# A change to a kernel

A Trainium2 kernel in Tile. Each change is traced through the code before it is run; then its result is given, and at the end why.

## The inputs

From the reference program:

~~~python
D_MODEL = 2048
BATCH = 1
SEQ = 256
DEPTH = 1
ATTN_WIDTH = D_MODEL // 2
CONV_WIDTH = D_MODEL - ATTN_WIDTH
HEAD_DIM = 128
N_HEADS = ATTN_WIDTH // HEAD_DIM
IN_COLS = 3 * ATTN_WIDTH + 2 * CONV_WIDTH
BLOCK = 256
TOP_BLOCKS = 3
Q_CHUNK = 16
CONV_K = 31
N_BUCKETS = 32
MAX_DISTANCE = 128
N_GROUPS = 4
EXPERTS_PER_GROUP = 8
N_EXPERTS = N_GROUPS * EXPERTS_PER_GROUP
EXPERT_TOP_K = 2
D_EXPERT = 256
PLE_DIM = 256
ALPHA = (2 * DEPTH) ** 0.25
BETA = (8 * DEPTH) ** -0.25
LN_EPS = 1e-5
kernel_name = "hymba_moba_conformer_hmoe_deepnorm"
_drawn_inputs = setup_inputs
def setup_inputs(seed: int = 0) -> dict:
    key = jax.random.key(seed)
    ks = jax.random.split(key, 24)
    f32 = jnp.float32
    nrm = lambda k, shape, s: jax.random.normal(k, shape, f32) * s
    return {
        "x": nrm(ks[0], (BATCH, SEQ, D_MODEL), 1.0),
        "p": nrm(ks[1], (DEPTH, BATCH, SEQ, PLE_DIM), 1.0),
        "w_in": nrm(ks[2], (DEPTH, D_MODEL, IN_COLS), D_MODEL ** -0.5),
        "conv_w": nrm(ks[3], (DEPTH, CONV_K, CONV_WIDTH), CONV_K ** -0.5),
        "conv_b": nrm(ks[4], (DEPTH, CONV_WIDTH), 0.02),
        "conv_ln_g": 1.0 + nrm(ks[5], (DEPTH, CONV_WIDTH), 0.02),
        "conv_ln_b": nrm(ks[6], (DEPTH, CONV_WIDTH), 0.02),
        "w_out": nrm(ks[7], (DEPTH, ATTN_WIDTH + CONV_WIDTH, D_MODEL), BETA * D_MODEL ** -0.5),
        "rel_bias": nrm(ks[8], (N_BUCKETS, N_HEADS), 0.5),
        "ln1_g": 1.0 + nrm(ks[9], (DEPTH, D_MODEL), 0.02),
        "ln1_b": nrm(ks[10], (DEPTH, D_MODEL), 0.02),
        "router_g_w": nrm(ks[11], (DEPTH, D_MODEL, N_GROUPS), D_MODEL ** -0.5),
        "router_g_b": nrm(ks[12], (DEPTH, N_GROUPS), 0.01),
        "router_e_w": nrm(ks[13], (DEPTH, D_MODEL, N_EXPERTS), D_MODEL ** -0.5),
        "router_e_b": nrm(ks[14], (DEPTH, N_EXPERTS), 0.01),
        "expert_w_gu": nrm(ks[15], (DEPTH, N_EXPERTS, D_MODEL, 2 * D_EXPERT), D_MODEL ** -0.5),
        "expert_w_down": nrm(ks[16], (DEPTH, N_EXPERTS, D_EXPERT, D_MODEL), BETA * D_EXPERT ** -0.5),
        "ln2_g": 1.0 + nrm(ks[17], (DEPTH, D_MODEL), 0.02),
        "ln2_b": nrm(ks[18], (DEPTH, D_MODEL), 0.02),
        "ple_w": nrm(ks[19], (DEPTH, PLE_DIM, D_MODEL), 0.5 * PLE_DIM ** -0.5),
        "ple_gate_w": nrm(ks[20], (DEPTH, D_MODEL, D_MODEL), D_MODEL ** -0.5),
    }
def setup_inputs(seed=0):
    import zlib
    import numpy as np
    out = dict(_drawn_inputs(seed))
    spreads = {}
    factors = {'conv_b': 3.532,
     'conv_ln_g': 6.003,
     'conv_ln_b': 5.896,
     'router_g_b': 6.491,
     'router_e_b': 5.383,
     'ln2_g': 2.909,
     'ln2_b': 2.928}
    for name, (base, spread) in spreads.items():
        noise = np.random.default_rng([zlib.crc32(name.encode()), seed]).standard_normal(out[name].shape)
        drawn = base * np.exp(spread * noise) if base else spread * noise
        out[name] = __import__('jax').numpy.asarray(drawn.astype(out[name].dtype))
    for name, factor in factors.items():
        out[name] = (out[name] * factor).astype(out[name].dtype)
    return out
~~~

## The kernel

This version passes the check below. Parts that the changes do not touch are left out, as marked.

~~~python
# ... lines 1 to 4 stand in the diff
from concourse import mybir
from concourse._compat import with_exitstack
F32 = mybir.dt.float32
F32R = mybir.dt.float32r
I32 = mybir.dt.int32
AF = mybir.ActivationFunctionType
ALU = mybir.AluOpType
AX = mybir.AxisListType
SP = mybir.EngineType.SP
P = 128
T = 256
NT = 2
D = 2048
KT = D // P
NH = 8
CT = 8
CONV_K = 31
NE = 32
EPG = 8
NG = 4
CH = 512
NCH = D // CH
NB = 32
# ... lines 28 to 37 stand in the diff
    nf = np.maximum(n, me).astype(np.float32)
    large = me + (np.log(nf / np.float32(me)) / np.log(128 / me) * (NB - me)).astype(np.int32)
    large = np.minimum(large, NB - 1)
    return np.where(n < me, n, large)
def _constants():
    cols, where = [], {}
    def put(name, a):
        full = np.zeros((P, a.shape[1]), np.float32)
        full[: a.shape[0]] = a
        where[name] = (sum(c.shape[1] for c in cols), a.shape[1])
# ... lines 48 to 56 stand in the diff
    put("iota", np.tile(np.arange(P), (P, 1)))
    put("descg", np.tile(NG - np.arange(NG), (P, 1)))
    put("desce", np.tile(NE - np.arange(NE), (P, 1)))
    e = np.arange(NE)
    st = np.isin(e, STATIC)
    kmul = np.where(st, 0, NE)
    kadd = np.where(st, -1 - e, NE - 1 - e)
    put("kmul", np.tile(kmul, (P, 1)))
    put("kadd", np.tile(kadd, (P, 1)))
# ... lines 66 to 71 stand in the diff
    oh[_t5_bucket(dist), i] = (dist >= 0)
    oh[NB] = dist < 0
# ... lines 74 to 111 stand in the diff
        return t
# ... lines 113 to 121 stand in the diff
        PE.matmul(o, lh, rh, start=start, stop=False)
        PE.matmul(o, lh, rl, start=False, stop=False)
        PE.matmul(o, ll, rh, start=False, stop=stop)
    def rstd_of(var, r, tmp):
        ACT.activation(r, var, AF.Sqrt, bias=epsc, scale=1.0)
        DVE.reciprocal(r, r)
        DVE.tensor_scalar(tmp, var, EPS, None, op0=ALU.add)
        DVE.tensor_tensor(tmp, tmp, r, op=ALU.mult)
        DVE.tensor_tensor(tmp, tmp, r, op=ALU.mult)
# ... lines 131 to 173 stand in the diff
                kt = hf * 8 + k
                a, b = X(kt)
                mm3(o, wh[:, k * P:(k + 1) * P], wl[:, k * P:(k + 1) * P], a, b, kt == 0, kt == KT - 1)
        return o
    ypad = CONV_K - 1
    yall = ap.tile([P, CT, T], F32, tag="yall", name="yall")
# ... lines 180 to 198 stand in the diff
                wh, wl = wsplit(w[:, hf * 1024:(hf + 1) * 1024], f"wsv{c}{g}{hf}")
                for k in range(2):
                    kt = g * 4 + hf * 2 + k
                    a, b = X(kt)
                    for t in range(NT):
                        ts_ = slice(t * P, (t + 1) * P)
                        rh, rl = wh[:, k * CH:(k + 1) * CH], wl[:, k * CH:(k + 1) * CH]
# ... lines 206 to 237 stand in the diff
        DVE.scalar_tensor_tensor(pr[:, 0:P], s[:, 0:P], SCALE, biasn[:, h, P:T], op0=ALU.mult, op1=ALU.add)
        DVE.scalar_tensor_tensor(pr[:, P:], s[:, P:P + T], SCALE, biasn[:, h], op0=ALU.mult, op1=ALU.add)
        nm = ap.tile([P, 2], F32, tag="nm", bufs=2, name=f"nm{h}")
        DVE.tensor_reduce(nm[:, 0:1], pr[:, 0:P], axis=AX.X, op=ALU.max, negate=True)
        DVE.tensor_reduce(nm[:, 1:2], pr[:, P:], axis=AX.X, op=ALU.max, negate=True)
        sm = ap.tile([P, 2], F32, tag="sm", bufs=2, name=f"sm{h}")
        ACT.activation(pr[:, 0:P], pr[:, 0:P], AF.Exp, bias=nm[:, 0:1], accum_out=sm[:, 0:1])
        ACT.activation(pr[:, P:], pr[:, P:], AF.Exp, bias=nm[:, 1:2], accum_out=sm[:, 1:2])
# ... lines 246 to 274 stand in the diff
                wh, wl = wsplit(w[:, hf * 1024:(hf + 1) * 1024], f"wso{c}{g}{hf}")
                for k in range(2):
                    kt = g * 4 + hf * 2 + k
                    first = gi == 0 and hf == 0 and k == 0
                    last = gi == 3 and hf == 1 and k == 1
                    for t in range(NT):
                        ts_ = slice(t * P, (t + 1) * P)
                        rh, rl = wh[:, k * CH:(k + 1) * CH], wl[:, k * CH:(k + 1) * CH]
                        mm3(o[t], mixh[kt][:, ts_], mixl[kt][:, ts_], rh, rl, first, last)
        for t in range(NT):
            cs = slice(c * CH, (c + 1) * CH)
# ... lines 286 to 331 stand in the diff
    DVE.tensor_copy(lg, lps)
    G_ = lg[:, :, 0:NG]
    E_ = lg[:, :, NG:]
    def rt(name, n, pool=None):
        return (pool or bp).tile([P, NT, n], F32, name=name)
    def bc(a, n):
        return a.to_broadcast([P, NT, n])
    def cb(name, n):
        return C(name).unsqueeze(1).to_broadcast([P, NT, n])
    def first_max(src, desc, n, name):
        m = rt(f"{name}m", 1)
        DVE.tensor_reduce(m, src, axis=AX.X, op=ALU.max)
        q = rt(f"{name}q", n)
        DVE.tensor_tensor(q, src, bc(m, n), op=ALU.is_equal)
        DVE.tensor_tensor(q, q, cb(desc, n), op=ALU.mult)
        mq = rt(f"{name}mq", 1)
        DVE.tensor_reduce(mq, q, axis=AX.X, op=ALU.max)
        oh = rt(f"{name}oh", n)
        DVE.tensor_tensor(oh, q, bc(mq, n), op=ALU.is_equal)
# ... lines 351 to 353 left out
    DVE.tensor_tensor(gd, G_, bc(gm, NG), op=ALU.subtract)
    ACT.activation(gd, gd, AF.Exp)
    pg_ = rt("pg_", 1)
    DVE.tensor_reduce(pg_, gd, axis=AX.X, op=ALU.add)
# ... lines 358 to 367 left out
    DVE.tensor_tensor(el2, el2, el, op=ALU.add)
    m2, oh2 = first_max(el2, "desce", NE, "f")
    rr = rt("rr", 1)
    DVE.tensor_tensor(rr, m2, m1, op=ALU.subtract)
    ACT.activation(rr, rr, AF.Exp)
    den = rt("den", 1)
    DVE.tensor_scalar(den, rr, 1.0, None, op0=ALU.add)
    DVE.tensor_tensor(den, den, pg_, op=ALU.mult)
# ... lines 376 to 378 left out
    DVE.tensor_tensor(c2, c1, rr, op=ALU.mult)
    Aas = rt("Aas", NE)
    DVE.tensor_tensor(Aas, oh1, oh2, op=ALU.add)
    comb = rt("comb", NE, rp)
    cmb2 = rt("cmb2", NE)
# ... lines 384 to 395 stand in the diff
    krow = bp.tile([NE, NE], F32, name="krow")
    DVE.tensor_tensor(krow, cnt[:NE, 0:NE], C("kmul")[:NE], op=ALU.mult)
    DVE.tensor_tensor(krow, krow, C("kadd")[:NE], op=ALU.add)
    kcol = bp.tile([NE, 1], F32, name="kcol")
    DVE.tensor_scalar(kcol, cnt[:NE, 64:65], C("kmulc")[:NE], C("kaddc")[:NE], op0=ALU.mult, op1=ALU.add)
    kgt = bp.tile([NE, NE], F32, name="kgt")
    DVE.tensor_scalar(kgt, krow, kcol, None, op0=ALU.is_gt)
    rank = bp.tile([NE, 1], F32, name="rank")
# ... lines 404 to 410 stand in the diff
    pm = rt("pm", NE)
# ... lines 412 to 424 stand in the diff
    sc = rp.tile([P, 2, NT, NE], F32, name="sc")
    DVE.tensor_copy(sc, srt)
    poss = sc[:, 0]
    combs = sc[:, 1]
    for t in range(NT):
# ... lines 430 to 510 stand in the diff
                for t in range(NT):
                    for hx in (hh, hl):
                        PE.matmul(xp[:, k].rearrange("p (b s) -> p b s", b=2),
                                  hx[t][:, kt * P:(kt + 1) * P], S[:, t, :, :P],
                                  start=i == 0, stop=i == 3)
                        i += 1
            xs = cp.tile([P, 2, T], F32, tag="XT", bufs=10, name=f"XT{name}{q}")
            if q % 2:
                ACT.copy(xs, xp)
# ... lines 520 to 630 stand in the diff
                        ts_ = slice(t * P, (t + 1) * P)
                        rh, rl = wh[:, k * CH:(k + 1) * CH], wl[:, k * CH:(k + 1) * CH]
                        mm3(o[t], h2h[:, kt, ts_], h2l[:, kt, ts_], rh, rl, kt == 0, kt == KT - 1)
# ... lines 634 to 642 stand in the diff
    a = {k: np.asarray(v) for k, v in i.items()}
    xx = a["x"][0]
    w = a["w_in"][0]
    d = {}
    d["xT"] = f(xx.T.reshape(2, 8, P, T).transpose(0, 2, 1, 3).reshape(2, P, D))
    d["x"] = f(xx)
    sm = np.zeros((P, _SN), np.float32)
    def put(name, v):
        o, n = _SW[name]
        sm[:v.shape[0], o:o + n] = v.reshape(v.shape[0], n)
    put("convw", a["conv_w"][0].T.reshape(CT, P, CONV_K).transpose(1, 0, 2))
# ... lines 654 to 656 left out
    rw = np.concatenate([a["router_g_w"][0], a["router_e_w"][0]], 1)
# ... lines 658 to 674 left out
def kernel(**inputs):
# ... lines 676 to 680 left out
    for name, a in _layout(inputs).items():
        arrays[f"in_{name}_dram"] = a
        args.append(nc.dram_tensor(f"in_{name}_dram", a.shape, mybir.dt.from_np(a.dtype), kind="ExternalInput").ap())
# ... lines 684 to 688 left out
~~~

## The check

Each version is built for the chip and then run in the instruction-level simulator with its race detector on. The run must end, and the outputs must be finite and agree with the reference within bounds. A version can fail by a data race, a semaphore race, a deadlock, NaN or inf, wrong values, a read of memory that it has not written, or a refusal by the build. The simulator fills memory that was never written with NaN and refuses most reads of bytes that still belong to an earlier tile. Tile gives a tile its slot at its first write; tiles of one tag take their slots in the order in which the code first writes them, while other ready work may be reordered; a deadlock over slots is found when the kernel is built.

## Change 1, to the kernel above

~~~diff
--- before.py
+++ after.py
@@ -1,4 +1,4 @@
-from contextlib import ExitStack
+from contextlib import ExitStack, contextmanager
 import numpy as np
 import concourse.bass as bass
 import concourse.tile as tile
@@ -28,10 +28,14 @@
 EPS = 1e-5
 ALPHA = 2.0 ** 0.25
 SCALE = P ** -0.5
-RING = 4
+RING = 6
 STATIC = (0,)
 N_DENSE = 3
-CAPS = {128: (3, 7), 64: (7, 15), 32: (15, 31)}
+BLOCKS = (((15, 32), (3, 128)), ((7, 64), (19, 32)), ((4, 128), (9, 64)),
+          ((23, 32), (5, 128)), ((11, 64), (6, 128)), ((13, 64), (27, 32)))
+SIDE_FROM, SIDE_EVERY = 6, 6
+CONV_LATE = 600
+CNORM_AT = 5
 def _t5_bucket(n):
     n = np.maximum(n, 0)
     me = NB // 2
@@ -48,9 +52,7 @@
         cols.append(full)
     p = np.arange(P)
     put("ident", np.eye(P))
-    put("anti", np.eye(P)[::-1])
     put("ones", np.ones((P, P)))
-    put("avg", np.full((P, P), 1.0 / (CT * P)))
     put("tri", (p[:, None] < p[None, :]).astype(np.float32))
     put("st64", (p[:, None] % 64 == np.arange(64)[None]).astype(np.float32))
     put("st32", (p[:, None] % 32 == np.arange(32)[None]).astype(np.float32))
@@ -66,6 +68,8 @@
     put("kmulc", kmul[:, None])
     put("kaddc", kadd[:, None])
     put("ecol", e[:, None])
+    put("anti", np.eye(P)[::-1])
+    put("avg", np.full((P, P), 1.0 / (CT * P)))
     i = np.arange(384)
     dist = 255 - i
     oh = np.zeros((NB + 1, 384), np.float32)
@@ -74,38 +78,50 @@
     put("bucket", oh)
     return np.concatenate(cols, 1).astype(np.float32), where
 _CONST, _CW = _constants()
-_SMALLS = (("convw", CT * CONV_K), ("convb", CT), ("clng", CT), ("clnb", CT),
-           ("rw", KT * 36), ("rb", 1), ("relb", NH), ("pT", 2 * T))
+_CE = _CW["anti"][0]
+_SMALLS = (("convw", CT * CONV_K), ("convb", CT), ("clng", CT), ("clnb", CT), ("relb", NH),
+           ("rw", KT * 36), ("rb", 1), ("pT", 2 * T))
 _SW, _o = {}, 0
 for _n, _s in _SMALLS:
     _SW[_n] = (_o, _s)
     _o += _s
 _SN = _o
+_SE = _SW["rw"][0]
 @with_exitstack
 def tile_trunk(ctx, tc, xT, x, smalls, consts, win_m, win_v, wout, lnrows,
                gu, dn, plew, wgate, out):
     nc = tc.nc
     PE, ACT, DVE, POOL = nc.tensor, nc.scalar, nc.vector, nc.gpsimd
+    @contextmanager
+    def later(off):
+        p = tc.cur_priority
+        tc.cur_priority = p + off
+        yield
+        tc.cur_priority = p
     base = ctx.enter_context(tc.tile_pool(name="base", bufs=1))
     ringp = ctx.enter_context(tc.tile_pool(name="ring", bufs=RING))
-    wsp = ctx.enter_context(tc.tile_pool(name="ws", bufs=2))
-    ps = ctx.enter_context(tc.tile_pool(name="ps", bufs=4, space=bass.MemoryType.PSUM))
+    ps = ctx.enter_context(tc.tile_pool(name="ps", bufs=1, space=bass.MemoryType.PSUM))
     dram = ctx.enter_context(tc.tile_pool(name="dram", bufs=1, space=bass.MemoryType.DRAM))
-    cst = base.tile([P, _CONST.shape[1]], F32, name="cst")
-    sml = base.tile([P, _SN], F32, name="sml")
+    rp = ctx.enter_context(tc.tile_pool(name="rp", bufs=1, side="right"))
+    NC1 = _CE
+    cst = base.tile([P, NC1], F32, name="cst")
     z = [base.tile([P, D], F32, name=f"z{t}") for t in range(NT)]
+    epsc = base.tile([P, 1], F32, name="epsc")
+    DVE.memset(epsc, EPS)
+    stM, stA, stB, stW = ExitStack(), ExitStack(), ExitStack(), ExitStack()
+    mp = stM.enter_context(tc.tile_pool(name="mp", bufs=1, side="right"))
+    wsp = stW.enter_context(tc.tile_pool(name="ws", bufs=2))
+    ap = stA.enter_context(tc.tile_pool(name="ap", bufs=1))
+    cst2 = ap.tile([P, _CONST.shape[1] - NC1], F32, name="cst2")
+    sml = ap.tile([P, _SE], F32, name="sml")
     def C(name):
         o, n = _CW[name]
-        return cst[:, o:o + n]
+        return cst[:, o:o + n] if o < NC1 else cst2[:, o - NC1:o - NC1 + n]
     def S_(name):
         o, n = _SW[name]
         return sml[:, o:o + n]
-    epsc = base.tile([P, 1], F32, name="epsc")
-    DVE.memset(epsc, EPS)
-    def acc(shape, name):
-        return ps.tile(shape, F32, tag="a", name=name)
-    def aux(shape, name):
-        return ps.tile(shape, F32, tag="b", name=name)
+    def pst(shape, name, tag):
+        return ps.tile(shape, F32, tag=tag, bufs={"g": 4, "d": 2, "x": 2}[tag], name=name)
     def load(src, name):
         t = ringp.tile([P, D], F32, tag="ring", name=name)
         nc.sync.dma_start(t, src)
@@ -113,9 +129,11 @@
     def split(src, h, l):
         ACT.copy(h, src)
         DVE.tensor_tensor(l, src, h.bitcast(F32), op=ALU.subtract)
-    def wsplit(src, name):
-        h = wsp.tile([P, D // 2], F32R, tag="wh", name=f"{name}h")
-        l = wsp.tile([P, D // 2], F32R, tag="wl", name=f"{name}l")
+    def wsplit(src, name, pool=None):
+        n = src.shape[-1]
+        pool = pool or wsp
+        h = pool.tile([P, n], F32R, tag="wh", bufs=2, name=f"{name}h")
+        l = pool.tile([P, n], F32R, tag="wl", bufs=2, name=f"{name}l")
         split(src, h, l)
         return h, l
     def mm3(o, lh, ll, rh, rl, start, stop):
@@ -131,43 +149,19 @@
         DVE.tensor_scalar(tmp, tmp, -0.5, 1.5, op0=ALU.mult, op1=ALU.add)
         DVE.tensor_tensor(r, r, tmp, op=ALU.mult)
     xstage = [load(xT[i], f"xT{i}") for i in range(2)]
-    nc.sync.dma_start(sml, smalls)
-    nc.sync.dma_start(cst, consts)
-    stB = ExitStack()
-    stM = ExitStack()
-    stA = ExitStack()
-    rp = ctx.enter_context(tc.tile_pool(name="rp", bufs=1, side="right"))
-    mp = stM.enter_context(tc.tile_pool(name="mp", bufs=1))
-    ap = stA.enter_context(tc.tile_pool(name="ap", bufs=1))
     xh = [ap.tile([P, 8, T], F32R, name=f"xh{i}") for i in range(2)]
     xl = [ap.tile([P, 8, T], F32R, name=f"xl{i}") for i in range(2)]
     for i in range(2):
-        split(xstage[i].rearrange("p (k t) -> p k t", k=8), xh[i], xl[i])
+        for q in range(4):
+            qs = slice(2 * q, 2 * q + 2)
+            split(xstage[i].rearrange("p (k t) -> p k t", k=8)[:, qs], xh[i][:, qs], xl[i][:, qs])
     def X(kt):
         return xh[kt // 8][:, kt % 8], xl[kt // 8][:, kt % 8]
     mixh = [mp.tile([P, T], F32R, name=f"mixh{i}") for i in range(KT)]
     mixl = [mp.tile([P, T], F32R, name=f"mixl{i}") for i in range(KT)]
-    relm = ap.tile([NB + 1, NH], F32, name="relm")
-    DVE.memset(relm, -1e30)
-    DVE.tensor_copy(relm[:NB], S_("relb")[:NB])
-    wps = aux([P, CH], "wps")
-    PE.matmul(wps[:NH, :384], relm, C("bucket")[:NB + 1], start=True, stop=True)
-    wsb = ap.tile([NH, 384], F32, name="wsb")
-    ACT.copy(wsb, wps[:NH, :384])
-    wdr = dram.tile([NH, 384], F32, name="wdr")
-    nc.gpsimd.dma_start(wdr, wsb)
-    hank = ap.tile([P, NH, T], F32, tag="yall", name="hank")
-    wap = wdr[:]
-    nc.gpsimd.dma_start(
-        hank, bass.AP(tensor=wap.tensor, offset=wap.offset, ap=[[1, P], [384, NH], [1, T]]))
-    biasn = ap.tile([P, NH, T], F32, name="biasn")
-    for i in range(4):
-        fp = aux([P, 2, T], f"flip{i}")
-        PE.matmul(fp, C("anti"), hank[:, 2 * i:2 * i + 2], start=True, stop=True)
-        ACT.copy(biasn[:, 2 * i:2 * i + 2], fp)
     def projT(m, name):
         w = load(win_m[m], f"w{name}")
-        o = acc([P, CH], f"p{name}")[:, :T]
+        o = pst([P, CH], f"p{name}", "g")[:, :T]
         for hf in range(2):
             wh, wl = wsplit(w[:, hf * 1024:(hf + 1) * 1024], f"ws{name}{hf}")
             for k in range(8):
@@ -180,19 +174,24 @@
     cw = S_("convw").rearrange("p (c k) -> p c k", c=CT)
     for c in range(CT):
         pa = projT(24 + c, f"a{c}")
+        if c == 0:
+            nc.sync.dma_start(sml, smalls[:, :_SE])
+            nc.sync.dma_start(cst, consts[:, :NC1])
+            nc.sync.dma_start(cst2, consts[:, NC1:])
         pg = projT(32 + c, f"g{c}")
-        u = ap.tile([P, ypad + T], F32, tag="u", bufs=4, name=f"u{c}")
+        u = ap.tile([P, ypad + T], F32, tag="u", bufs=CT, name=f"u{c}")
         sg = ap.tile([P, T], F32, tag="sg", bufs=2, name=f"sg{c}")
         POOL.memset(u[:, :ypad], 0.0)
         ACT.activation(sg, pg, AF.Sigmoid)
         DVE.tensor_tensor(u[:, ypad:], pa, sg, op=ALU.mult)
         y = yall[:, c]
-        DVE.tensor_scalar(y, u[:, 0:T], cw[:, c, 0:1], S_("convb")[:, c:c + 1], op0=ALU.mult, op1=ALU.add)
-        for k in range(1, CONV_K):
-            DVE.scalar_tensor_tensor(y, u[:, k:k + T], cw[:, c, k:k + 1], y, op0=ALU.mult, op1=ALU.add)
+        with later(CONV_LATE):
+            DVE.tensor_scalar(y, u[:, 0:T], cw[:, c, 0:1], S_("convb")[:, c:c + 1], op0=ALU.mult, op1=ALU.add)
+            for k in range(1, CONV_K):
+                DVE.scalar_tensor_tensor(y, u[:, k:k + T], cw[:, c, k:k + 1], y, op0=ALU.mult, op1=ALU.add)
     v = [ap.tile([P, NH * P], F32, name=f"v{t}") for t in range(NT)]
     for c in range(2):
-        o = [acc([P, CH], f"pv{c}{t}") for t in range(NT)]
+        o = [pst([P, CH], f"pv{c}{t}", "g") for t in range(NT)]
         for g in range(4):
             w = load(win_v[c, g], f"wv{c}{g}")
             for hf in range(2):
@@ -206,32 +205,53 @@
                         mm3(o[t], a[:, ts_], b[:, ts_], rh, rl, kt == 0, kt == KT - 1)
         for t in range(NT):
             ACT.copy(v[t][:, c * CH:(c + 1) * CH], o[t])
-    mean = aux([P, CH], "cmean")[:, :T]
-    for c in range(CT):
-        PE.matmul(mean, C("avg"), yall[:, c], start=c == 0, stop=c == CT - 1)
-    for c in range(CT):
-        DVE.tensor_tensor(yall[:, c], yall[:, c], mean, op=ALU.subtract)
-    cvar = aux([P, CH], "cvar")[:, :T]
-    for c in range(CT):
-        sq = ap.tile([P, T], F32, tag="sg", bufs=2, name=f"sq{c}")
-        ACT.activation(sq, yall[:, c], AF.Square)
-        PE.matmul(cvar, C("avg"), sq, start=c == 0, stop=c == CT - 1)
-    crs = ap.tile([P, T], F32, name="crs")
-    ctmp = ap.tile([P, T], F32, name="ctmp")
-    rstd_of(cvar, crs, ctmp)
-    for c in range(CT):
-        DVE.tensor_tensor(yall[:, c], yall[:, c], crs, op=ALU.mult)
-        cs = ap.tile([P, T], F32, tag="sg", bufs=2, name=f"cs{c}")
-        ACT.activation(cs, yall[:, c], AF.Silu, bias=S_("clnb")[:, c:c + 1], scale=S_("clng")[:, c:c + 1])
-        split(cs, mixh[NH + c], mixl[NH + c])
+    relm = ap.tile([NB + 1, NH], F32, name="relm")
+    DVE.memset(relm, -1e30)
+    DVE.tensor_copy(relm[:NB], S_("relb")[:NB])
+    wps = pst([P, CH], "wps", "x")
+    PE.matmul(wps[:NH, :384], relm, C("bucket")[:NB + 1], start=True, stop=True)
+    wsb = ap.tile([NH, 384], F32, name="wsb")
+    ACT.copy(wsb, wps[:NH, :384])
+    wdr = dram.tile([NH, 384], F32, name="wdr")
+    nc.gpsimd.dma_start(wdr, wsb)
+    hank = ap.tile([P, NH, T], F32, name="hank")
+    wap = wdr[:]
+    nc.gpsimd.dma_start(
+        hank, bass.AP(tensor=wap.tensor, offset=wap.offset, ap=[[1, P], [384, NH], [1, T]]))
+    for i in range(4):
+        fp = pst([P, 2, T], f"flip{i}", "x")
+        PE.matmul(fp, C("anti"), hank[:, 2 * i:2 * i + 2], start=True, stop=True)
+        ACT.copy(hank[:, 2 * i:2 * i + 2], fp)
+    biasn = hank
+    def conv_norm():
+        mean = pst([P, CH], "cmean", "x")[:, :T]
+        for c in range(CT):
+            PE.matmul(mean, C("avg"), yall[:, c], start=c == 0, stop=c == CT - 1)
+        for c in range(CT):
+            DVE.tensor_tensor(yall[:, c], yall[:, c], mean, op=ALU.subtract)
+        cvar = pst([P, CH], "cvar", "x")[:, :T]
+        for c in range(CT):
+            sq = ap.tile([P, T], F32, tag="sg", bufs=2, name=f"sq{c}")
+            ACT.activation(sq, yall[:, c], AF.Square)
+            PE.matmul(cvar, C("avg"), sq, start=c == 0, stop=c == CT - 1)
+        crs = ap.tile([P, T], F32, name="crs")
+        ctmp = ap.tile([P, T], F32, name="ctmp")
+        rstd_of(cvar, crs, ctmp)
+        for c in range(CT):
+            DVE.tensor_tensor(yall[:, c], yall[:, c], crs, op=ALU.mult)
+            cs = ap.tile([P, T], F32, tag="sg", bufs=2, name=f"cs{c}")
+            ACT.activation(cs, yall[:, c], AF.Silu, bias=S_("clnb")[:, c:c + 1], scale=S_("clng")[:, c:c + 1])
+            split(cs, mixh[NH + c], mixl[NH + c])
     for h in range(NH):
+        if h == CNORM_AT:
+            conv_norm()
         pq = projT(h, f"q{h}")
         pk = projT(NH + h, f"k{h}")
         qT = ap.tile([P, T], F32, tag="qT", bufs=2, name=f"qT{h}")
         kT = ap.tile([P, T], F32, tag="kT", bufs=2, name=f"kT{h}")
         ACT.copy(qT, pq)
         ACT.copy(kT, pk)
-        s = aux([P, CH], f"s{h}")
+        s = pst([P, CH], f"s{h}", "x")
         PE.matmul(s[:, 0:P], qT[:, 0:P], kT[:, 0:P], start=True, stop=True)
         PE.matmul(s[:, P:P + T], qT[:, P:T], kT, start=True, stop=True)
         pr = ap.tile([P, 3 * P], F32, tag="pr", bufs=2, name=f"pr{h}")
@@ -246,29 +266,37 @@
         DVE.reciprocal(sm, sm)
         DVE.tensor_scalar(pr[:, 0:P], pr[:, 0:P], sm[:, 0:1], None, op0=ALU.mult)
         DVE.tensor_scalar(pr[:, P:], pr[:, P:], sm[:, 1:2], None, op0=ALU.mult)
-        tp = aux([P, CH], f"tp{h}")
+        tp = pst([P, CH], f"tp{h}", "x")
         for i in range(3):
             PE.transpose(tp[:, i * P:(i + 1) * P], pr[:, i * P:(i + 1) * P], C("ident"))
         pt = ap.tile([P, 3 * P], F32, tag="pt", bufs=2, name=f"pt{h}")
         ACT.copy(pt, tp[:, :3 * P])
-        av = aux([P, CH], f"av{h}")[:, :T]
+        av = pst([P, CH], f"av{h}", "d")[:, :T]
         hs = slice(h * P, (h + 1) * P)
         PE.matmul(av, v[0][:, hs], pt[:, 0:T], start=True, stop=False)
         PE.matmul(av[:, P:], v[1][:, hs], pt[:, T:], start=False, stop=True)
         split(av, mixh[h], mixl[h])
     stA.close()
-    bp = stB.enter_context(tc.tile_pool(name="bp", bufs=1, side="right"))
+    bp = stB.enter_context(tc.tile_pool(name="bp", bufs=1))
+    rw = bp.tile([P, KT * 36 + 1], F32, name="rw")
+    o_ = _SW["rw"][0]
+    nc.sync.dma_start(rw, smalls[:, o_:o_ + KT * 36 + 1])
     for t in range(NT):
         nc.sync.dma_start(z[t], x[t * P:(t + 1) * P])
     lng = bp.tile([P, D], F32, name="lng")
     lnb = bp.tile([P, D], F32, name="lnb")
-    nc.scalar.dma_start(lng, lnrows[0:1].to_broadcast([P, D]))
-    nc.scalar.dma_start(lnb, lnrows[1:2].to_broadcast([P, D]))
+    nc.sync.dma_start(lng, lnrows[0:1].to_broadcast([P, D]))
+    nc.sync.dma_start(lnb, lnrows[1:2].to_broadcast([P, D]))
     st1 = [bp.tile([P, NCH, 6], F32, name=f"st1{t}") for t in range(NT)]
+    rwh = bp.tile([P, KT, P], F32R, name="rwh")
+    rwl = bp.tile([P, KT, P], F32R, name="rwl")
+    POOL.memset(rwh.bitcast(F32), 0.0)
+    POOL.memset(rwl.bitcast(F32), 0.0)
+    split(rw[:, :KT * 36].rearrange("p (k n) -> p k n", k=KT), rwh[:, :, :36], rwl[:, :, :36])
     def stats(zt, st, c):
         DVE.bn_stats(st[:, c], zt[:, c * CH:(c + 1) * CH])
     for c in range(NCH):
-        o = [acc([P, CH], f"po{c}{t}") for t in range(NT)]
+        o = [pst([P, CH], f"po{c}{t}", "g") for t in range(NT)]
         for gi, g in enumerate((2, 3, 0, 1)):
             w = load(wout[c, g], f"wo{c}{g}")
             for hf in range(2):
@@ -286,46 +314,41 @@
             DVE.scalar_tensor_tensor(z[t][:, cs], z[t][:, cs], ALPHA, o[t], op0=ALU.mult, op1=ALU.add)
             stats(z[t], st1[t], c)
     stM.close()
-    stH = ExitStack()
-    hp = stH.enter_context(tc.tile_pool(name="hp", bufs=1))
+    hTp_ = ExitStack()
+    hp = ctx.enter_context(tc.tile_pool(name="hp", bufs=1, side="right"))
     def norm_stats(st, pool, name):
         mv = pool.tile([P, 2], F32, name=f"mv{name}")
         DVE.bn_aggr(mv, st)
         r = pool.tile([P, 1], F32, name=f"r{name}")
         tmp = pool.tile([P, 1], F32, name=f"rt{name}")
         rstd_of(mv[:, 1:2], r, tmp)
-        return mv, r
-    def norm_chunk(zt, mv, r, g, b, c):
-        cs = slice(c * CH, (c + 1) * CH)
-        DVE.tensor_scalar(zt[:, cs], zt[:, cs], mv[:, 0:1], r, op0=ALU.subtract, op1=ALU.mult)
-        DVE.tensor_tensor(zt[:, cs], zt[:, cs], g[:, cs], op=ALU.mult)
-        DVE.tensor_tensor(zt[:, cs], zt[:, cs], b[:, cs], op=ALU.add)
+        nmr = pool.tile([P, 1], F32, name=f"nr{name}")
+        DVE.scalar_tensor_tensor(nmr, mv[:, 0:1], -1.0, r, op0=ALU.mult, op1=ALU.mult)
+        return nmr, r
+    def norm_transpose(zt, t, nmr, r, g, b, Th, Tl, name):
+        for c in range(NCH):
+            cs = slice(c * CH, (c + 1) * CH)
+            ACT.activation(zt[:, cs], zt[:, cs], AF.Identity, bias=nmr, scale=r)
+            DVE.tensor_tensor(zt[:, cs], zt[:, cs], g[:, cs], op=ALU.mult)
+            DVE.tensor_tensor(zt[:, cs], zt[:, cs], b[:, cs], op=ALU.add)
+            tp = pst([P, 4, P], f"tr{name}{t}{c}", "x")
+            for k in range(4):
+                kt = c * 4 + k
+                PE.transpose(tp[:, k], zt[:, kt * P:(kt + 1) * P], C("ident"))
+            split(tp, Th[:, c * 4:c * 4 + 4, t * P:(t + 1) * P], Tl[:, c * 4:c * 4 + 4, t * P:(t + 1) * P])
     hTh = hp.tile([P, KT, T], F32R, name="hTh")
     hTl = hp.tile([P, KT, T], F32R, name="hTl")
     hh = [hp.tile([P, D], F32R, name=f"hh{t}") for t in range(NT)]
     hl = [hp.tile([P, D], F32R, name=f"hl{t}") for t in range(NT)]
-    rwh = bp.tile([P, KT, P], F32R, name="rwh")
-    rwl = bp.tile([P, KT, P], F32R, name="rwl")
-    POOL.memset(rwh.bitcast(F32), 0.0)
-    POOL.memset(rwl.bitcast(F32), 0.0)
-    split(S_("rw").rearrange("p (k n) -> p k n", k=KT), rwh[:, :, :36], rwl[:, :, :36])
-    def norm_transpose(zt, t, mv, r, g, b, Th, Tl, name):
-        for c in range(NCH):
-            norm_chunk(zt, mv, r, g, b, c)
-            tp = aux([P, 4, P], f"tr{name}{t}{c}")
-            for k in range(4):
-                kt = c * 4 + k
-                PE.transpose(tp[:, k], zt[:, kt * P:(kt + 1) * P], C("ident"))
-            split(tp, Th[:, c * 4:c * 4 + 4, t * P:(t + 1) * P], Tl[:, c * 4:c * 4 + 4, t * P:(t + 1) * P])
     for t in range(NT):
-        mv, r = norm_stats(st1[t], bp, f"n1{t}")
-        norm_transpose(z[t], t, mv, r, lng, lnb, hTh, hTl, "h")
-    lgp = acc([P, CH], "lgp")[:, :T]
+        nmr, r = norm_stats(st1[t], bp, f"n1{t}")
+        norm_transpose(z[t], t, nmr, r, lng, lnb, hTh, hTl, "h")
+    lgp = pst([P, CH], "lgp", "g")[:, :T]
     for kt in range(KT):
         mm3(lgp, rwh[:, kt], rwl[:, kt], hTh[:, kt], hTl[:, kt], kt == 0, kt == KT - 1)
     lgT = bp.tile([36, T], F32, name="lgT")
-    ACT.activation(lgT, lgp[:36], AF.Identity, bias=S_("rb")[:36], scale=1.0)
-    lps = aux([P, NT, 36], "lps")
+    ACT.activation(lgT, lgp[:36], AF.Identity, bias=rw[:36, KT * 36:], scale=1.0)
+    lps = pst([P, NT, 36], "lps", "x")
     for t in range(NT):
         PE.transpose(lps[:, t], lgT[:, t * P:(t + 1) * P], C("ident")[:36, :36])
     lg = bp.tile([P, NT, 36], F32, name="lg")
@@ -384,12 +407,12 @@
     DVE.tensor_tensor(comb, oh1, bc(c1, NE), op=ALU.mult)
     DVE.tensor_tensor(cmb2, oh2, bc(c2, NE), op=ALU.mult)
     DVE.tensor_tensor(comb, comb, cmb2, op=ALU.add)
-    cnt = aux([P, CH], "cnt")
+    cnt = pst([P, CH], "cnt", "x")
     PE.matmul(cnt[:, 0:NE], C("ones"), Aas[:, 0], start=True, stop=False)
     PE.matmul(cnt[:, 0:NE], C("ones"), Aas[:, 1], start=False, stop=True)
     PE.matmul(cnt[:NE, 64:65], Aas[:, 0], C("ones")[:, 0:1], start=True, stop=False)
     PE.matmul(cnt[:NE, 64:65], Aas[:, 1], C("ones")[:, 0:1], start=False, stop=True)
-    pos = aux([P, NT, NE], "pos")
+    pos = pst([P, NT, NE], "pos", "x")
     PE.matmul(pos[:, 0], C("tri"), Aas[:, 0], start=True, stop=True)
     PE.matmul(pos[:, 1], C("ones"), Aas[:, 0], start=True, stop=False)
     PE.matmul(pos[:, 1], C("tri"), Aas[:, 1], start=False, stop=True)
@@ -404,7 +427,7 @@
     DVE.tensor_reduce(rank, kgt, axis=AX.X, op=ALU.add)
     perm = bp.tile([NE, NE], F32, name="perm")
     DVE.tensor_scalar(perm, C("iota")[:NE, :NE], rank, None, op0=ALU.is_equal)
-    ordp = aux([P, CH], "ordp")
+    ordp = pst([P, CH], "ordp", "x")
     PE.matmul(ordp[0:1, 0:NE], C("ecol")[:NE], perm, start=True, stop=True)
     order = rp.tile([1, NE], I32, name="order")
     DVE.tensor_copy(order, ordp[0:1, 0:NE])
@@ -412,13 +435,13 @@
     DVE.tensor_scalar(pm, pos, 1.0, None, op0=ALU.add)
     DVE.tensor_tensor(pm, pm, Aas, op=ALU.mult)
     DVE.tensor_scalar(pm, pm, -1.0, None, op0=ALU.add)
-    tps = aux([P, CH], "tps")
+    tps = pst([P, CH], "tps", "x")
     for t in range(NT):
         PE.transpose(tps[:NE, t * P:(t + 1) * P], pm[:, t], C("ident"))
         PE.transpose(tps[:NE, T + t * P:T + (t + 1) * P], comb[:, t], C("ident"))
     tsb = bp.tile([NE, 2 * T], F32, name="tsb")
     ACT.copy(tsb, tps[:NE])
-    srt = aux([P, 2, NT, NE], "srt")
+    srt = pst([P, 2, NT, NE], "srt", "x")
     for i in range(2):
         for t in range(NT):
             PE.matmul(srt[:, i, t], tsb[:, i * T + t * P:i * T + (t + 1) * P], perm, start=True, stop=True)
@@ -430,81 +453,95 @@
         split(z[t], hh[t], hl[t])
         ACT.mul(z[t], z[t], ALPHA)
     stB.close()
+    stW.close()
     stC = ExitStack()
     cp = stC.enter_context(tc.tile_pool(name="cp", bufs=1))
-    def expert_pieces(src):
+    def sources(src):
         kind, i = src
         if kind == "static":
-            e = i
-            gs = [gu[e, g] for g in range(4)]
-            ds_ = [dn[e, k] for k in range(2)]
+            gs = [gu[i, g] for g in range(4)]
+            ds_ = [dn[i, k] for k in range(2)]
         else:
             e = nc.values_load(order[0:1, i:i + 1], engines=[SP], min_val=0, max_val=NE - 1,
                                skip_runtime_bounds_check_because="an expert's index from a permutation")
             gs = [gu[bass.ds(e, 1), g].rearrange("o p f -> (o p) f") for g in range(4)]
             ds_ = [dn[bass.ds(e, 1), k].rearrange("o p f -> (o p) f") for k in range(2)]
-        name = f"{kind[0]}{i}"
-        g = [load(a, f"gu{name}_{n}") for n, a in enumerate(gs)]
-        d = [load(a, f"dn{name}_{n}") for n, a in enumerate(ds_)]
-        return name, g, d
+        return f"{kind[0]}{i}", gs, ds_
+    def activate(nat, w, name):
+        at = cp.tile([P, T], F32, tag="at", bufs=3, name=f"at{name}")
+        ACT.activation(at, nat[:, :T], AF.Silu)
+        DVE.scalar_tensor_tensor(at, at, w, nat[:, T:], op0=ALU.mult, op1=ALU.mult)
+        return at
     def dense(src, cw_):
-        name, gp, dp = expert_pieces(src)
-        F = [acc([P, CH], f"F{name}_{i}")[:, :T] for i in range(4)]
+        name, gs, ds_ = sources(src)
+        F = [pst([P, CH], f"F{name}_{t}", "g") for t in range(NT)]
         for g in range(4):
-            for hf in range(2):
-                wh, wl = wsplit(gp[g][:, hf * 1024:(hf + 1) * 1024], f"wsg{name}{g}{hf}")
-                for k in range(2):
-                    kt = g * 4 + hf * 2 + k
-                    for fb in range(4):
-                        cs = slice(k * CH + fb * P, k * CH + (fb + 1) * P)
-                        mm3(F[fb], wh[:, cs], wl[:, cs], hTh[:, kt], hTl[:, kt],
-                            kt == 0, kt == KT - 1)
-        sg = cp.tile([P, 2, T], F32, tag="dsg", name=f"dsg{name}")
-        for i in range(2):
-            ACT.activation(sg[:, i], F[i], AF.Silu)
-            DVE.tensor_tensor(sg[:, i], sg[:, i], F[2 + i], op=ALU.mult)
+            gp = load(gs[g], f"gu{name}{g}")
+            for k in range(4):
+                kt = g * 4 + k
+                wh, wl = wsplit(gp[:, k * CH:(k + 1) * CH], f"wsg{name}{kt}", cp)
+                for t in range(NT):
+                    ts_ = slice(t * P, (t + 1) * P)
+                    mm3(F[t], hTh[:, kt, ts_], hTl[:, kt, ts_], wh, wl, kt == 0, kt == KT - 1)
+            yield
         ah = cp.tile([P, 2, T], F32R, tag="dah", name=f"dah{name}")
         al = cp.tile([P, 2, T], F32R, tag="dal", name=f"dal{name}")
-        split(sg, ah, al)
-        for half in range(2):
-            w = [wsplit(dp[k][:, half * 1024:(half + 1) * 1024], f"wsd{name}{half}{k}") for k in range(2)]
-            for c2_ in range(2):
-                n = half * 2 + c2_
+        for t in range(NT):
+            at = activate(F[t], cw_(t), f"{name}{t}")
+            tp = pst([P, 2, P], f"dtp{name}{t}", "x")
+            for k in range(2):
+                PE.transpose(tp[:, k], at[:, k * P:(k + 1) * P], C("ident"))
+            split(tp, ah[:, :, t * P:(t + 1) * P], al[:, :, t * P:(t + 1) * P])
+        dp = [load(ds_[k], f"dn{name}{k}") for k in range(2)]
+        for n in range(NCH):
+            cs = slice(n * CH, (n + 1) * CH)
+            o = [pst([P, CH], f"do{name}{n}{t}", "d") for t in range(NT)]
+            for k in range(2):
+                wh, wl = wsplit(dp[k][:, cs], f"wsd{name}{n}{k}", cp)
                 for t in range(NT):
-                    o = aux([P, CH], f"do{name}{n}{t}")
                     ts_ = slice(t * P, (t + 1) * P)
-                    for k in range(2):
-                        cs = slice(c2_ * CH, (c2_ + 1) * CH)
-                        mm3(o, ah[:, k, ts_], al[:, k, ts_], w[k][0][:, cs], w[k][1][:, cs], k == 0, k == 1)
-                    zs = z[t][:, n * CH:(n + 1) * CH]
-                    DVE.scalar_tensor_tensor(zs, o, cw_(t), zs, op0=ALU.mult, op1=ALU.add)
-    def gather_block(r0, M, name):
-        G = P // M
-        W = (2 * G - 1) * M
-        S = cp.tile([P, NT, 2, 224], F32R, tag="S", bufs=2, name=f"S{name}")
-        Sw = cp.tile([P, NT, 2 * P], F32, tag="Sw", name=f"Sw{name}")
-        io = C("iota")[:, :M].unsqueeze(1)
-        for t in range(NT):
-            for b in range(2):
-                ra = r0 + b * G
+                    mm3(o[t], ah[:, k, ts_], al[:, k, ts_], wh, wl, k == 0, k == 1)
+            for t in range(NT):
+                DVE.tensor_tensor(z[t][:, cs], z[t][:, cs], o[t], op=ALU.add)
+            if n == 1:
+                yield
+        yield
+    def gather(blocks, name):
+        S = cp.tile([P, NT, 2, 224], F32R, tag="S", bufs=1, name=f"S{name}")
+        info = []
+        for b, (r0, M) in enumerate(blocks):
+            G = P // M
+            W = (2 * G - 1) * M
+            io = C("iota")[:, :M].unsqueeze(1).to_broadcast([P, G, M])
+            Sw = cp.tile([P, NT, P], F32, tag="Sw", name=f"Sw{name}{b}")
+            for t in range(NT):
                 DVE.tensor_tensor(
-                    S[:, t, b, :P].rearrange("p (g m) -> p g m", g=G),
-                    io.to_broadcast([P, G, M]),
-                    poss[:, t, ra:ra + G].unsqueeze(2).to_broadcast([P, G, M]), op=ALU.is_equal)
+                    S[:, t, b, :P].rearrange("p (g m) -> p g m", g=G), io,
+                    poss[:, t, r0:r0 + G].unsqueeze(2).to_broadcast([P, G, M]), op=ALU.is_equal)
                 if G > 1:
                     DVE.tensor_copy(S[:, t, b, P:W], S[:, t, b, :W - P].bitcast(F32))
                 DVE.tensor_tensor(
-                    Sw[:, t, b * P:(b + 1) * P].rearrange("p (g m) -> p g m", g=G),
+                    Sw[:, t].rearrange("p (g m) -> p g m", g=G),
                     S[:, t, b, :P].bitcast(F32).rearrange("p (g m) -> p g m", g=G),
-                    combs[:, t, ra:ra + G].unsqueeze(2).to_broadcast([P, G, M]), op=ALU.mult)
-        wp = aux([P, CH], f"wp{name}")[:, :T]
-        for t in range(NT):
-            PE.matmul(wp, C("ones"), Sw[:, t], start=t == 0, stop=t == 1)
-        wrow = cp.tile([P, T], F32, tag="wrow", bufs=2, name=f"wrow{name}")
-        ACT.copy(wrow, wp)
+                    combs[:, t, r0:r0 + G].unsqueeze(2).to_broadcast([P, G, M]), op=ALU.mult)
+            wp = pst([P, 2], f"wp{name}{b}", "x")
+            for t in range(NT):
+                PE.matmul(wp[:, 0:1], Sw[:, t], C("ones")[:, 0:1], start=t == 0, stop=t == 1)
+            w = cp.tile([P, 1], F32, tag="w", bufs=4, name=f"w{name}{b}")
+            ACT.copy(w, wp[:, 0:1])
+            tabs = []
+            for n in range(G):
+                tp = pst([P, CH], f"stp{name}{b}{n}", "x")[:, :T]
+                o = ((G - n) % G) * M
+                for t in range(NT):
+                    PE.transpose(tp[:, t * P:(t + 1) * P], S[:, t, b, o:o + P].bitcast(F32), C("ident"))
+                sct = cp.tile([P, T], F32R, tag="sct", bufs=8, name=f"sct{name}{b}{n}")
+                ACT.copy(sct, tp)
+                tabs.append(sct)
+            info.append((r0, M, w, tabs, f"{name}{b}"))
         XT = []
         for q in range(8):
-            xp = aux([P, 2, T], f"xp{name}{q}")
+            xp = pst([P, 2, T], f"xp{name}{q}", "x")
             for k in range(2):
                 kt = q * 2 + k
                 i = 0
@@ -520,111 +557,124 @@
             else:
                 DVE.tensor_copy(xs, xp)
             XT.append(xs)
-        return G, S, wrow, XT
-    def scatter_tables(S, b, G, M, name):
-        res = []
-        for n in range(G):
-            tp = aux([P, CH], f"stp{name}{n}")[:, :T]
-            o = ((G - n) % G) * M
+        return info, XT
+    def block(info, XT, b, before_down=None):
+        r0, M, w, tabs, name = info
+        G = P // M
+        st = {128: None, 64: "st64", 32: "st32"}[M]
+        srcs = [sources(("rank", r0 + e)) for e in range(G)]
+        nat = pst([P, CH], f"nat{name}", "g") if G > 1 else None
+        for e in range(G):
+            _, gs, _ = srcs[e]
+            s0 = b * P + e * M
+            pg = pst([P, CH], f"pg{name}{e}", "g")
+            for g in range(4):
+                gp = load(gs[g], f"gu{name}{e}{g}")
+                for k in range(4):
+                    kt = g * 4 + k
+                    j = kt % G
+                    PE.matmul(pg[j * M:(j + 1) * M], XT[kt // 2][:, kt % 2, s0:s0 + M],
+                              gp[:, k * CH:(k + 1) * CH],
+                              start=kt < G, stop=kt >= KT - G, tile_position=(0, j * M) if G > 1 else None)
+                yield
+            if G > 1:
+                pgs = cp.tile([P, CH], F32, tag="pgs", bufs=2, name=f"pgs{name}{e}")
+                ACT.copy(pgs, pg)
+                PE.matmul(nat[e * M:(e + 1) * M], C(st), pgs, start=True, stop=True,
+                          tile_position=(0, e * M))
+            else:
+                nat = pg
+        at = activate(nat, w, name)
+        tp = pst([P, 2, P], f"atp{name}", "x")
+        for k in range(2):
+            PE.transpose(tp[:, k], at[:, k * P:(k + 1) * P], C("ident"))
+        aT = cp.tile([P, 2, P], F32, tag="aT", bufs=2, name=f"aT{name}")
+        DVE.tensor_copy(aT, tp)
+        if before_down:
+            before_down()
+        Yh = [cp.tile([P, CH], F32R, tag="Yh", bufs=4, name=f"Yh{name}{n}") for n in range(NCH)]
+        Yl = [cp.tile([P, CH], F32R, tag="Yl", bufs=4, name=f"Yl{name}{n}") for n in range(NCH)]
+        for e in range(G):
+            _, _, ds_ = srcs[e]
+            dp = [load(ds_[k], f"dn{name}{e}{k}") for k in range(2)]
+            for q in range(4 // G):
+                dps = pst([P, CH], f"dp{name}{e}{q}", "d")
+                for k in range(2):
+                    for n in range(q * G, (q + 1) * G):
+                        j = (n + e) % G
+                        PE.matmul(dps[j * M:(j + 1) * M], aT[:, k, e * M:(e + 1) * M],
+                                  dp[k][:, n * CH:(n + 1) * CH],
+                                  start=k == 0, stop=k == 1, tile_position=(0, j * M) if G > 1 else None)
+                for n in range(q * G, (q + 1) * G):
+                    j = (n + e) % G
+                    js = slice(j * M, (j + 1) * M)
+                    split(dps[js], Yh[n][js], Yl[n][js])
+            yield
+            yield
+        for n in range(NCH):
             for t in range(NT):
-                PE.transpose(tp[:, t * P:(t + 1) * P], S[:, t, b, o:o + P].bitcast(F32), C("ident"))
-            sct = cp.tile([P, T], F32R, tag="sct", bufs=5, name=f"sct{name}{n}")
-            ACT.copy(sct, tp)
-            res.append(sct)
-        return res
-    def routed(src, M, eb, slot0, XT, wrow, Yh, Yl):
-        G = P // M
-        name, gp, dp = expert_pieces(src)
-        st = {128: C("ident"), 64: C("st64"), 32: C("st32")}[M]
-        pg = acc([P, CH], f"pg{name}")
-        for kt in range(KT):
-            j = kt % G
-            PE.matmul(pg[j * M:(j + 1) * M], XT[kt // 2][:, kt % 2, slot0:slot0 + M],
-                      gp[kt // 4][:, (kt % 4) * CH:(kt % 4 + 1) * CH],
-                      start=kt < G, stop=kt >= KT - G, tile_position=(0, j * M) if G > 1 else None)
-        pgs = cp.tile([P, CH], F32, tag="pgs", bufs=2, name=f"pgs{name}")
-        ACT.copy(pgs, pg)
-        F = aux([P, 4, M], f"F{name}")
-        for b in range(4):
-            PE.matmul(F[:, b], pgs[:, b * P:(b + 1) * P], st, start=True, stop=True)
-        at = cp.tile([P, 2, M], F32, tag="at", bufs=2, name=f"at{name}")
-        ACT.activation(at, F[:, 0:2], AF.Silu)
-        DVE.tensor_tensor(at, at, F[:, 2:4], op=ALU.mult)
-        DVE.tensor_tensor(at, at, wrow[:, slot0:slot0 + M].unsqueeze(1).to_broadcast([P, 2, M]), op=ALU.mult)
-        for q in range(4 // G):
-            dps = acc([P, CH], f"dp{name}{q}")
-            for k in range(2):
-                for n in range(q * G, (q + 1) * G):
-                    j = (n + eb) % G
-                    PE.matmul(dps[j * M:(j + 1) * M], at[:, k], dp[k][:, n * CH:(n + 1) * CH],
-                              start=k == 0, stop=k == 1, tile_position=(0, j * M) if G > 1 else None)
-            for n in range(q * G, (q + 1) * G):
-                j = (n + eb) % G
-                js = slice(j * M, (j + 1) * M)
-                split(dps[js], Yh[n][js], Yl[n][js])
-    def group(r0, M, interleave=()):
-        name = f"{M}_{r0}"
-        G, S, wrow, XT = gather_block(r0, M, name)
-        il = list(interleave)
-        for b in range(2):
-            tabs = scatter_tables(S, b, G, M, f"{name}{b}")
-            Yh = [cp.tile([P, CH], F32R, tag="Yh", bufs=4, name=f"Yh{name}{b}{n}") for n in range(NCH)]
-            Yl = [cp.tile([P, CH], F32R, tag="Yl", bufs=4, name=f"Yl{name}{b}{n}") for n in range(NCH)]
-            for eb in range(G):
-                routed(("rank", r0 + b * G + eb), M, eb, b * P + eb * M, XT, wrow, Yh, Yl)
-                if il:
-                    il.pop(0)()
-            for n in range(NCH):
-                for t in range(NT):
-                    o = aux([P, CH], f"so{name}{b}{n}{t}")
-                    ts_ = slice(t * P, (t + 1) * P)
-                    sct = tabs[n % G]
-                    PE.matmul(o, sct[:, ts_], Yh[n], start=True, stop=False)
-                    PE.matmul(o, sct[:, ts_], Yl[n], start=False, stop=True)
-                    zs = z[t][:, n * CH:(n + 1) * CH]
-                    DVE.tensor_tensor(zs, zs, o, op=ALU.add)
+                o = pst([P, CH], f"so{name}{n}{t}", "x")
+                ts_ = slice(t * P, (t + 1) * P)
+                sct = tabs[n % G]
+                PE.matmul(o, sct[:, ts_], Yh[n], start=True, stop=False)
+                PE.matmul(o, sct[:, ts_], Yl[n], start=False, stop=True)
+                zs = z[t][:, n * CH:(n + 1) * CH]
+                DVE.tensor_tensor(zs, zs, o, op=ALU.add)
+    def main_stream():
+        nxt = [gather(BLOCKS[0], "p0")]
+        for i in range(len(BLOCKS)):
+            info, XT = nxt[0]
+            def ahead(i=i):
+                if i + 1 < len(BLOCKS):
+                    nxt[0] = gather(BLOCKS[i + 1], f"p{i + 1}")
+            yield from block(info[0], XT, 0)
+            yield from block(info[1], XT, 1, ahead)
+    def side_stream():
+        for r in range(N_DENSE):
+            yield from dense(("rank", r), lambda t, r=r: combs[:, t, r:r + 1])
     for e in STATIC:
-        dense(("static", e), lambda t, e=e: comb[:, t, e:e + 1])
-    def rdense(r):
-        return lambda: dense(("rank", r), lambda t: combs[:, t, r:r + 1])
-    nop = lambda: None
-    group(15, 32, [nop, rdense(0), nop, nop, rdense(1)])
-    group(3, 128)
-    group(7, 64, [nop, rdense(2)])
-    group(5, 128)
-    group(11, 64)
-    group(23, 32)
+        for _ in dense(("static", e), lambda t, e=e: comb[:, t, e:e + 1]):
+            pass
+    side = side_stream()
+    for i, _ in enumerate(main_stream()):
+        if i >= SIDE_FROM and (i - SIDE_FROM) % SIDE_EVERY == SIDE_EVERY - 1:
+            next(side, None)
+    for _ in side:
+        pass
     stC.close()
-    stH.close()
     stD = ExitStack()
     dp_ = stD.enter_context(tc.tile_pool(name="dp", bufs=1))
     g2 = dp_.tile([P, D], F32, name="g2")
     b2 = dp_.tile([P, D], F32, name="b2")
-    nc.scalar.dma_start(g2, lnrows[2:3].to_broadcast([P, D]))
-    nc.scalar.dma_start(b2, lnrows[3:4].to_broadcast([P, D]))
-    h2h = dp_.tile([P, KT, T], F32R, name="h2h")
-    h2l = dp_.tile([P, KT, T], F32R, name="h2l")
+    pT = dp_.tile([P, 2, T], F32, name="pT")
+    o_ = _SW["pT"][0]
+    nc.sync.dma_start(pT, smalls[:, o_:o_ + 2 * T].rearrange("p (k t) -> p k t", k=2))
+    nc.sync.dma_start(g2, lnrows[2:3].to_broadcast([P, D]))
+    nc.sync.dma_start(b2, lnrows[3:4].to_broadcast([P, D]))
+    h2h, h2l = hTh, hTl
     st2 = [dp_.tile([P, NCH, 6], F32, name=f"st2{t}") for t in range(NT)]
-    pw = [dp_.tile([P, D], F32, name=f"pw{k}") for k in range(2)]
-    for k in range(2):
-        nc.sync.dma_start(pw[k], plew[k])
+    pw = [load(plew[k], f"pw{k}") for k in range(2)]
+    ple = [dp_.tile([P, D], F32, name=f"ple{t}") for t in range(NT)]
+    with later(300):
+        for c in range(NCH):
+            cs = slice(c * CH, (c + 1) * CH)
+            for t in range(NT):
+                pl = pst([P, CH], f"pl{c}{t}", "x")
+                for k in range(2):
+                    PE.matmul(pl, pT[:, k, t * P:(t + 1) * P], pw[k][:, cs], start=k == 0, stop=k == 1)
+                ACT.copy(ple[t][:, cs], pl)
     for t in range(NT):
         for c in range(NCH):
             stats(z[t], st2[t], c)
-        mv, r = norm_stats(st2[t], dp_, f"n2{t}")
-        norm_transpose(z[t], t, mv, r, g2, b2, h2h, h2l, "H")
-    pT = S_("pT").rearrange("p (k t) -> p k t", k=2)
+        nmr, r = norm_stats(st2[t], dp_, f"n2{t}")
+        norm_transpose(z[t], t, nmr, r, g2, b2, h2h, h2l, "H")
     for c in range(NCH):
         cs = slice(c * CH, (c + 1) * CH)
-        pl = [aux([P, CH], f"pl{c}{t}") for t in range(NT)]
-        for t in range(NT):
-            for k in range(2):
-                PE.matmul(pl[t], pT[:, k, t * P:(t + 1) * P], pw[k][:, cs], start=k == 0, stop=k == 1)
-        o = [acc([P, CH], f"pe{c}{t}") for t in range(NT)]
+        o = [pst([P, CH], f"pe{c}{t}", "g") for t in range(NT)]
         for g in range(4):
             w = load(wgate[c, g], f"wg{c}{g}")
             for hf in range(2):
-                wh, wl = wsplit(w[:, hf * 1024:(hf + 1) * 1024], f"wse{c}{g}{hf}")
+                wh, wl = wsplit(w[:, hf * 1024:(hf + 1) * 1024], f"wse{c}{g}{hf}", dp_)
                 for k in range(2):
                     kt = g * 4 + hf * 2 + k
                     for t in range(NT):
@@ -634,9 +684,9 @@
         for t in range(NT):
             sg = dp_.tile([P, CH], F32, tag="osg", bufs=4, name=f"osg{c}{t}")
             ACT.activation(sg, o[t], AF.Sigmoid)
-            DVE.tensor_tensor(sg, sg, pl[t], op=ALU.mult)
+            DVE.tensor_tensor(sg, sg, ple[t][:, cs], op=ALU.mult)
             DVE.tensor_tensor(sg, sg, z[t][:, cs], op=ALU.add)
-            nc.scalar.dma_start(out[t * P:(t + 1) * P, cs], sg)
+            nc.sync.dma_start(out[t * P:(t + 1) * P, cs], sg)
     stD.close()
 def _layout(i):
     f = lambda a: np.ascontiguousarray(np.asarray(a))
~~~

### Trace

1. The diff, hunk by hunk.
- Imports and constants: `RING = 6`, `BLOCKS`, side-stream cadence. Constant columns reordered so `anti`, `avg`, `bucket` come last; `relb` moves before `rw`.
- Pools: `ps` gets tags g/d/x with 4/2/2 banks; `cst` split into `cst` and `cst2`; `sml` shortened and put in `ap`; `mp` goes to the right side, `ws` closes through `stW`.
- `later` offsets priority. `u` gets 8 slots. Bias work moves after v and flips `hank` in place. Conv norm runs at h == 5.
- `rw` has its own load; norms use ACT Identity with `nmr`; `hp` goes right.
- Experts: token-major dense generator, gather of two blocks of different M, `block` generator, interleaved streams.
- Tail: `pT`, ring-held `pw`, `ple` in SBUF, `h2h, h2l = hTh, hTl`.

2. Are the split constants read under the right tile while it lives? Columns before `anti`: 128·3 + 64 + 32 + 128 + 4 + 32·3 + 3 = 711, so `cst` holds 711 and `cst2` 640. `C` chooses by `o < NC1`. After `stA.close()` the printed uses are ident, ones, tri, st64, st32, iota, ecol and the k tables, all in `cst`. `sml` covers 248 + 8·4 = 280 columns, ending at `rw`. The router bias is `rw[:36, KT * 36:]`, column 576 of the 577 loaded, exactly where `rb` follows `rw`. `pT` gets its own DMA. `cw = S_("convw")...` precedes the DMA but only forms a view; the DMA at c == 0 is coded before the first conv read. Closed.

3. Does SBUF fit? First phase: base 2848 + 16384 + 32 = 19264; ring 6·8192 = 49152; ws 16384; rp about 896; mp 32768. `ap`: 2560 + 1120 + 32768 (xh, xl) + 8192 (yall) + 8·1152 (u) + 2048 + 8192 (v) + 32 + 1536 + 8192 (hank) + 2048 + 4096 + 3072 + 3072, about 86 KB (decimal). The total is near 204,700 against the about 208 KiB that the Trainium skill's SBUF page gives as usable. Expert phase: 68416 + 896 + 65536 + `cp` (3072 + 8192 + 4096 + 3584 + 1024 + 128 + 8192 + 20480 + 4096 + 2048 + 16384 = 71296) = 206,144; spare about 6,700. The tail pools sum to less. It fits in each phase.

4. Does the pool nesting hold? Left: base, ring, ws, ap; ap closes, bp opens and closes, then ws, then cp. Right: rp, mp; mp closes, hp opens. `wsplit` with no pool is called only before `stW.close()`; later calls pass `cp` or `dp_`. Last in, first out on both sides.

5. Can the reduced x banks block the routing? `cnt` and `pos` take both. `krow` and `kcol` read `cnt` before `ordp` is written, so `ordp` takes that bank; `order` frees it; `pm` reads `pos`; `tps` takes one and `srt` the other. At most two are live at each point. In `conv_norm`, `cmean` and `cvar` likewise take at most two, and the following s5 needs one freed by the subtracts or by `rstd_of`.

6. Does `later` create a cycle? `pa` and `pg` are consumed by the sigmoid and the multiply outside the block; only `u` stays held, and eight slots serve eight tiles. At the tail, `pl` tiles are written before `tr` tiles of tag x in code order; their inputs are the `pw` loads and `pT`, which need nothing from `tr`. No cycle.

7. Can interleaving run tag g out of banks? At worst side F0, F1 are open while main holds `nat` and one `pg`: four live, four banks. If the side starts at the yield before `nat` is written, live are pg0, F0, F1, and `nat` is written only after the copy that ends pg0: three. The next `pg` follows the copy that frees the last one. A dense stream reads F in its fifth piece before the next dense starts, so two dense F pairs never coexist. Ring tag: dense holds two `dp` over the n == 1 yield, main holds at most two at once; four of six. Program order therefore always has a free slot, given that Tile takes slots from a free pool.

8. Does the ahead gather overrun `sct`, `XT`, `S`? `ahead` runs after all gate matmuls of block 1, so XT and S are already read in code order. `sct` live: block 1's tables plus the next pair's: 1+6, 4+3, 2+5, 1+3, 1+6, at most 7 of 8. `Yh`: four per block, released by its own scatter. `w` is read in `activate` before `ahead`.

9. Is the block arithmetic right? For (15, 32): G = 4, W = 7·32 = 224, the width of S. Table offset at most 96, so reads end at 224, all written. For M = 128 W = 128 and only `:P` is read. `pg` rows j = kt % 4 start at kt 0..3, stop at 12..15. `C(st)` sums the j slices into `nat[e*M:(e+1)*M]`; e = 0..3 covers 128 rows. Rows are slots, and `wp` with Sw stationary gives the weight per slot, also on partitions. The `scalar_tensor_tensor` has one PSUM input, which the PSUM page permits. In the down pass j = (n+e) % G fills every quadrant of `Yh[n]` over e, and the rotated table for n % G matches. Starts within `pg`, `nat` and `dps` are in distinct quadrants, so no `first_mm` clears another group's bits by the skill's zero-region rule.

10. Coverage of ranks: dense 0–2; 3, 4, 5, 6; pairs 7, 9, 11, 13; fours 15, 19, 23, 27, ending at 30. Rank 31 is the static expert. The caps match the old ranges. Main yields 6·28 = 168, giving 27 side steps for 18 needed, and the remainder loop drains.

11. Dense orientation: `hTh[:, kt, ts_]` stationary gives tokens on rows, gate in 0:256 and up in 256:512, weight `cw_(t)` per token. Since the weight is applied before the linear down product, the sum is the same. `nmr` = −mean·r gives r·z − mean·r, the old norm.

12. In-place `hank`: the matmul reads slice 2i before the copy from `fp` writes that slice; other slices are disjoint, and Tile tracks the write after read. `hTh` rewritten in the tail waits similarly for the dense reads on the same tile.

13. Weighing: no certain fault was found. The riskiest new access is tag g shared between the two streams, closed by the count of four live banks and by `activate` reading F before the next dense opens. Lines 351–378 of routing are partly unseen. The forecast is a pass, with residual risk in slot order and tight space.

Verdict before the run: it passes the check (chance of passing: 80 in 100).

### Result

The version passed the check.

## Why change 1 passed

A near version deadlocked:

~~~text
DeadlockException: Deadlock detected!
Tile Swp11_4698 (needed by I-4701, InstTensorTensor from kernel.py::523) is waiting for a slot of tag 'Sw' of pool 'cp' (bufs=1); all of that tag's slots are held by Swp10_4676.
Tile Sp2_5419 (needed by I-5421, InstTensorTensor from kernel.py::518) is waiting for a slot of tag 'S' of pool 'cp' (bufs=1); all of that tag's slots are held by Sp1_4675.
Tile pgp003_4395 (needed by I-4398, InstMatmult from kernel.py::576) is waiting for a slot of tag 'g' of pool 'ps' (bufs=3); all of that tag's slots are held by Fr0_0_4348, Fr0_1_4349, natp00_4263.
[cut]
~~~

From that version to this one:

~~~diff
--- before.py
+++ after.py
@@ -122,5 +122,5 @@
         return sml[:, o:o + n]
     def pst(shape, name, tag):
-        return ps.tile(shape, F32, tag=tag, bufs={"g": 3, "d": 2, "x": 3}[tag], name=name)
+        return ps.tile(shape, F32, tag=tag, bufs={"g": 4, "d": 2, "x": 2}[tag], name=name)
     def load(src, name):
         t = ringp.tile([P, D], F32, tag="ring", name=name)
~~~

The easiest place to break was PSUM tag "g", shared by the main and side streams. For the first block `nat` stays live from e = 0 until `activate` after e = 3. The loop's `SIDE_FROM, SIDE_EVERY = 6, 6` first advances the side stream at yield index 11, the last yield of e = 2. There `dense` opens its F pair and keeps it until its fifth step, at index 35. When e = 3 needs `pg`, live tiles are the F pair and `nat`; `pg` is the fourth. `{"g": 4, "d": 2, "x": 2}` gives exactly four.

The near version had `{"g": 3, "d": 2, "x": 3}`. Its message names this moment: pgp003 waits for tag 'g' (bufs=3), held by Fr0_0, Fr0_1 and natp00. `nat` cannot end before e = 3 writes its rows. The F pair needs later gate pieces, whose loads follow e = 3's loads in the same ring, so they likely queue behind the blocked matmuls. The 'S' and 'Sw' waits are likely downstream.

The deciding rule: a tile needs a slot at its first write, as the check states, and Tile frees a slot only after every access to the tile that holds it. Dropping "x" from 3 to 2 was affordable, as this build and run show. The build refused the near version, so no program reached a chip.

The trace in hindsight. Step 7 decided it: it counted `nat`, one `pg` and the F pair as four live tiles in four banks, which is the set the near version's message names with one bank fewer. Step 5's two-bank count for tag "x" and step 6's ordering argument are borne out by the build, where a deadlock over slots would have been found. Recounted: 711 and 640 constant columns, 71,296 bytes in `cp`, 168 main yields, 27 side steps against 18 needed, and at most 7 live `sct` tiles all hold. Step 2's list of printed uses leaves out `desce`, which `first_max(el2, "desce", NE, "f")` reads; that table also lies before `anti`, so the step's conclusion stands. The tail's space claim in step 3 was not added up in the trace; the build settles it. Step 13 admits the left-out routing lines, which no step relied on.

To carry over. When two interleaved generators share a PSUM tag, step the yields by hand and count every tile still awaiting a later read at the moment the next one is first written, against that tag's `bufs`.
